# A change to a kernel

A Trainium2 kernel in Tile. Each change is traced through the code before it is run; then its result is given, and at the end why.

## The inputs

From the reference program:

~~~python
D_MODEL = 1024
BATCH = 1
SEQ = 1024
DEPTH = 1
CHUNK = 128
A_GROUPS = 8
A_WIDTH = 512
A_HEAD = A_WIDTH // A_GROUPS
B_WIDTH = 512
CONV_WIDTH = 3
C_WIDTH = 512
POOL_WINDOWS = (2, 4, 8, 16)
C_GROUP = C_WIDTH // len(POOL_WINDOWS)
IN_TOTAL = 3 * A_WIDTH + 4 * B_WIDTH + 2 * C_WIDTH + 3 * D_MODEL
RMS_EPS = 1e-6
LN_EPS = 1e-5
kernel_name = "hybrid_gmlp_shortconv_pool_gated_merge"
_first_inputs = setup_inputs
_narrow_inputs = setup_inputs
_drawn_inputs = setup_inputs
def setup_inputs(seed: int = 0) -> dict:
    key = jax.random.key(seed)
    ks = jax.random.split(key, 20)
    f32 = jnp.float32
    n = lambda k, shape: jax.random.normal(k, shape, dtype=f32)
    return {
        "x": n(ks[0], (BATCH, SEQ, D_MODEL)),
        "norm_g": 1.0 + 0.02 * n(ks[1], (DEPTH, D_MODEL)),
        "w_in": n(ks[2], (DEPTH, D_MODEL, IN_TOTAL)) * D_MODEL ** -0.5,
        "ln_g": 1.0 + 0.02 * n(ks[3], (DEPTH, A_WIDTH)),
        "ln_b": 0.02 * n(ks[4], (DEPTH, A_WIDTH)),
        "w_s": n(ks[5], (DEPTH, A_GROUPS, CHUNK, CHUNK)) * CHUNK ** -0.5,
        "b_s": 1.0 + 0.1 * n(ks[6], (DEPTH, A_GROUPS, CHUNK)),
        "conv_w": n(ks[7], (DEPTH, CONV_WIDTH, B_WIDTH)) * CONV_WIDTH ** -0.5,
        "conv_b": 0.02 * n(ks[8], (DEPTH, B_WIDTH)),
        "w_pool": n(ks[9], (DEPTH, len(POOL_WINDOWS), C_GROUP, C_GROUP)) * C_GROUP ** -0.5,
        "pool_scale": 1.0 + 0.02 * n(ks[10], (DEPTH, C_WIDTH)),
        "w_pa": n(ks[11], (DEPTH, A_WIDTH, D_MODEL)) * A_WIDTH ** -0.5,
        "w_pb": n(ks[12], (DEPTH, B_WIDTH, D_MODEL)) * B_WIDTH ** -0.5,
        "w_pc": n(ks[13], (DEPTH, C_WIDTH, D_MODEL)) * C_WIDTH ** -0.5,
        "w_o": n(ks[14], (DEPTH, D_MODEL, D_MODEL)) * D_MODEL ** -0.5,
        "final_g": 1.0 + 0.02 * n(ks[15], (D_MODEL,)),
    }
def setup_inputs(seed=0):
    import zlib
    import numpy as np
    out = dict(_first_inputs(seed))
    spreads = {}
    factors = {'norm_g': 3.328,
     'ln_g': 8.0,
     'ln_b': 8.0,
     'b_s': 2.889,
     'conv_b': 8.0,
     'pool_scale': 8.0,
     'final_g': 2.862}
    for name, (base, spread) in spreads.items():
        noise = np.random.default_rng([zlib.crc32(name.encode()), seed]).standard_normal(out[name].shape)
        drawn = base * np.exp(spread * noise) if base else spread * noise
        out[name] = __import__('jax').numpy.asarray(drawn.astype(out[name].dtype))
    for name, factor in factors.items():
        out[name] = (out[name] * factor).astype(out[name].dtype)
    return out
def setup_inputs(seed=0):
    out = dict(_narrow_inputs(seed))
    wider = {'ln_g': 11.51,
     'ln_b': 11.61,
     'b_s': 3.97,
     'conv_b': 5.62,
     'pool_scale': 5.78,
     'final_g': 3.22}
    for name, times in wider.items():
        mean = out[name].mean()
        out[name] = (mean + times * (out[name] - mean)).astype(out[name].dtype)
    return out
def setup_inputs(seed=0):
    import zlib
    import numpy as np
    out = dict(_drawn_inputs(seed))
    spreads = {}
    factors = {}
    for name, (base, spread) in spreads.items():
        noise = np.random.default_rng([zlib.crc32(name.encode()), seed]).standard_normal(out[name].shape)
        drawn = base * np.exp(spread * noise) if base else spread * noise
        out[name] = __import__('jax').numpy.asarray(drawn.astype(out[name].dtype))
    for name, factor in factors.items():
        out[name] = (out[name] * factor).astype(out[name].dtype)
    return out
~~~

## The kernel

This version passes the check below.

~~~python
from contextlib import ExitStack
import concourse.bass as bass
import concourse.tile as tile
from concourse import mybir
from concourse.masks import make_identity
from concourse._compat import with_exitstack
F32 = mybir.dt.float32
F32R = mybir.dt.float32r
AF = mybir.ActivationFunctionType
ALU = mybir.AluOpType
P = 128
S = 1024
D = 1024
NT = S // P
KT = D // P
KH = KT // 2
CW = 512
CT = CW // P
HALF = 512
RMS_EPS = 1e-6
LN_EPS = 1e-5
WINDOWS = (2, 4, 8, 16)
PAD = 16
U_V = 0
U_A = 4
U_B = 12
U_C = 28
U_G = 36
U_P = 60
U_O = 72
N_UNITS = 80
PRODUCTS = (("A11", "B11"), ("A12", "B21"), ("S2", "T2"), ("S3", "T3"),
            ("S1", "T1"), ("A22", "T4"), ("S4", "B22"))
BLOCKS = ("A11", "A12", "A22", "S1", "S2", "S3", "S4")
AHEAD = 6
RAW_AHEAD = 12
TOKENS = (0, 4, 1, 5, 2, 6, 3, 7)
@with_exitstack
def hybrid_layer(ctx: ExitStack, tc: tile.TileContext, x, units, ws, wpool, small, b_s, rows, out):
    nc = tc.nc
    const = ctx.enter_context(tc.tile_pool(name="const", bufs=1))
    big = ctx.enter_context(tc.tile_pool(name="big", bufs=1))
    dram = ctx.enter_context(tc.tile_pool(name="dram", bufs=1, space=bass.MemoryType.DRAM))
    psum = ctx.enter_context(tc.tile_pool(name="psum", bufs=8, space=bass.MemoryType.PSUM))
    BUFS = {"h": 14, "wc": 18, "raw": 4, "T": 3, "q": 6, "m": 5}
    def slot(tag, name, shape, dtype=F32):
        return big.tile(list(shape), dtype, name=name, tag=tag, bufs=BUFS[tag])
    def bank(name, shape=(P, HALF)):
        return psum.tile(list(shape), F32, name=name, tag="ps")
    def tsl(i, n=P):
        return slice(i * n, (i + 1) * n)
    def tt(eng, o, a, b, op):
        eng.tensor_tensor(out=o, in0=a, in1=b, op=op)
    def split_to(hi, lo, src, eng=None):
        nc.scalar.copy(out=hi, in_=src)
        tt(eng or nc.vector, lo, src, hi.bitcast(F32), ALU.subtract)
    def mm3(ps, wh, wl, bh, bl, first, last):
        nc.tensor.matmul(ps, lhsT=wh, rhs=bh, start=first, stop=False)
        nc.tensor.matmul(ps, lhsT=wh, rhs=bl, start=False, stop=False)
        nc.tensor.matmul(ps, lhsT=wl, rhs=bh, start=False, stop=last)
    tmp = const.tile([P, 3, 3, NT], F32, name="tmp")
    def rsqrt(src, scale, eps, at, dst=None):
        a, r, t = (tmp[:, at[0], e, at[1]] for e in range(3))
        nc.vector.tensor_scalar(out=a, in0=src, scalar1=scale, scalar2=eps, op0=ALU.mult, op1=ALU.add)
        root = nc.scalar.activation(out=t, in_=a, func=AF.Sqrt)
        nc.vector.reciprocal(out=r, in_=t)
        tt(nc.vector, t, r, r, ALU.mult)
        tt(nc.vector, t, t, a, ALU.mult)
        nc.vector.tensor_scalar(out=t, in0=t, scalar1=-0.5, scalar2=1.5, op0=ALU.mult, op1=ALU.add)
        if dst is not None:
            tt(nc.vector, dst, r, t, ALU.mult)
        return root, r, t
    xs, rawv, wv = {}, {}, {}
    def load_x(i):
        xs[i] = slot("m", f"x{i}", (P, D))
        nc.sync.dma_start(out=xs[i], in_=x[i])
    def load_v(j):
        rawv[j] = slot("raw", f"rawv{j}", (P, 2, CW))
        nc.sync.dma_start(out=rawv[j], in_=units[U_V + j])
    load_x(TOKENS[0])
    sm = const.tile([P, 28], F32, name="sm")
    nc.scalar.dma_start(out=sm, in_=small)
    ng, cw, cb, psc = sm[:, 0:8], sm[:, 8:20], sm[:, 20:24], sm[:, 24:28]
    warm = const.tile([P, 1], F32, name="warm")
    nc.gpsimd.memset(warm, 1.0)
    nc.scalar.activation(out=warm, in_=warm, func=AF.Sqrt)
    ident = const.tile([P, P], F32, name="ident")
    make_identity(nc, ident)
    pw = bank("warm_up", (P, KH, P))
    def keep_warm(n):
        for k in range(n):
            nc.tensor.transpose(out=pw[:, k % KH, :], in_=ident, identity=ident)
    keep_warm(24)
    load_v(0)
    load_x(TOKENS[1])
    for j in range(1, 4):
        load_v(j)
    for n in range(2, 5):
        load_x(TOKENS[n])
    bst = const.tile([P, CT, P], F32, name="bst")
    for half in range(2):
        nc.sync.dma_start(out=bst[64 * half:64 * half + 64], in_=b_s[half:half + 1].broadcast_to([64, CT, P]))
    cinv = const.tile([P, PAD], F32, name="cinv")
    for t in range(PAD):
        nc.gpsimd.memset(cinv[:, t:t + 1], 1.0 / (t + 1))
    norms = const.tile([P, 4, NT], F32, name="norms")
    mv = const.tile([P, NT, 2], F32, name="mv")
    stats = const.tile([P, NT, 6], F32, name="stats")
    hb = {}
    for name in BLOCKS:
        hb[name] = tuple(slot("h", f"{name}{c}", (P, KH, HALF), F32R) for c in "hl")
    v_dram = dram.tile([P, NT, CW], F32, name="v_dram")
    def norm(n):
        i = TOKENS[n]
        if i not in xs:
            load_x(i)
        ss = norms[:, 0, i:i + 1]
        junk = bank(f"sq{i}")
        for half in range(2):
            nc.scalar.activation(out=junk, in_=xs[i][:, tsl(half, HALF)], func=AF.Square,
                                 accum_out=norms[:, 2 + half, i:i + 1])
        tt(nc.vector, ss, norms[:, 2, i:i + 1], norms[:, 3, i:i + 1], ALU.add)
        roots[n], r, t = rsqrt(ss, 1.0 / D, RMS_EPS, (0, slice(i, i + 1)))
        nc.vector.tensor_scalar(out=xs[i], in0=xs[i], scalar1=r, scalar2=t, op0=ALU.mult, op1=ALU.mult)
    fs, parts, roots = {}, {}, {}
    def transposed(n):
        i = TOKENS[n]
        at = tsl(i % 4)
        for half in range(2):
            pt = bank(f"pt{i}_{half}", (P, KH, P))
            for k in range(KH):
                nc.tensor.transpose(out=pt[:, k, :], in_=xs[i][:, tsl(half * KH + k)], identity=ident)
            f = slot("q", f"f{i}_{half}", (P, KH, P))
            tt(nc.vector, f, pt, ng[:, tsl(half, KH)].unsqueeze(2).to_broadcast([P, KH, P]), ALU.mult)
            fs[i, half] = f
            if i >= 4 and half == 0:
                hi = slot("q", f"A21h{i}", (P, KH, P), F32R)
                lo = slot("q", f"A21l{i}", (P, KH, P), F32R)
            else:
                hi, lo = hb[("A11", "A12", None, "A22")[2 * (i // 4) + half]]
                hi, lo = hi[:, :, at], lo[:, :, at]
            split_to(hi, lo, f)
            parts[i, half] = (hi, lo)
    def project_v(n):
        i = TOKENS[n]
        pv = bank(f"pv{i}")
        for k in range(KT):
            if k == 2 and n + 1 < NT:
                transposed(n + 1)
                if n % 2 == 0:
                    combine(i)
            hi, lo = parts[i, k // KH]
            mm3(pv, hi[:, k % KH, :], lo[:, k % KH, :], wv[k][0], wv[k][1], k == 0, k == KT - 1)
        return pv
    def combine(i):
        at = tsl(i)
        f11, f12, f21, f22 = fs[i, 0], fs[i, 1], fs[i + 4, 0], fs[i + 4, 1]
        s = {}
        for name, a, b, op in (("S1", f21, f22, ALU.add), ("S2", "S1", f11, ALU.subtract),
                               ("S3", f11, f21, ALU.subtract), ("S4", f12, "S2", ALU.subtract)):
            s[name] = slot("T", f"{name}_{i}", (P, KH, P))
            tt(nc.gpsimd, s[name], s.get(a, a) if isinstance(a, str) else a, s[b] if isinstance(b, str) else b, op)
            hi, lo = hb[name]
            split_to(hi[:, :, at], lo[:, :, at], s[name], nc.vector if name == "S1" else nc.gpsimd)
    def gelu_v(i, pv):
        gv = slot("wc", f"gv{i}", (P, CW))
        with tc.issue_after(roots[NT - 1].ins):
            nc.scalar.activation(out=gv, in_=pv, func=AF.Gelu_apprx_tanh)
        nc.vector.bn_stats(out=stats[:, i, :], in_=gv)
        nc.vector.bn_aggr(out=mv[:, i, :], in_=stats[:, i, :])
        nc.sync.dma_start(out=v_dram[:, i, :], in_=gv)
    def split_v(k, hi_on, lo_on):
        wv[k] = (slot("wc", f"wvh{k}", (P, CW), F32R), slot("wc", f"wvl{k}", (P, CW), F32R))
        src = rawv[k // 2][:, k % 2, :]
        if hi_on is nc.scalar:
            hi_on.copy(out=wv[k][0], in_=src)
        else:
            hi_on.tensor_copy(out=wv[k][0], in_=src)
        tt(lo_on, wv[k][1], src, wv[k][0].bitcast(F32), ALU.subtract)
    norm(0)
    for k in range(2):
        split_v(k, nc.scalar, nc.gpsimd)
    transposed(0)
    keep_warm(10)
    norm(1)
    split_v(2, nc.scalar, nc.gpsimd)
    split_v(3, nc.scalar, nc.gpsimd)
    for k in range(4, KT):
        split_v(k, nc.vector, nc.gpsimd)
    pairs = []
    for kind, j in (("g", 0), ("g", 1), ("g", 2), ("a", 0), ("g", 3), ("a", 1), ("g", 4), ("a", 2), ("g", 5), ("a", 3)):
        u = (U_G if kind == "g" else U_A) + 2 * j
        pairs.append((kind, j, (u, u + 1)))
    for j in range(4):
        pairs.append(("b", j, (U_B + 4 * j, U_B + 4 * j + 1)))
        pairs.append(("bz", j, (U_B + 4 * j + 2, U_B + 4 * j + 3)))
    for j in range(4):
        pairs.append(("c", j, (U_C + 2 * j, U_C + 2 * j + 1)))
        pairs.append(("g", 6 + j, (U_G + 12 + 2 * j, U_G + 13 + 2 * j)))
    for j in range(10, 12):
        pairs.append(("g", j, (U_G + 2 * j, U_G + 2 * j + 1)))
    NP = 7 * len(pairs)
    raw, T, comb = {}, {}, {}
    def load_raw(u):
        if u not in raw:
            raw[u] = slot("raw", f"raw{u}", (P, 2, HALF))
            nc.sync.dma_start(out=raw[u], in_=units[u])
    def prep(n):
        p, r = divmod(n, 7)
        u0, u1 = pairs[p][2]
        load_raw(u0)
        load_raw(u1)
        b = {"B11": raw[u0][:, 0, :], "B21": raw[u0][:, 1, :], "B12": raw[u1][:, 0, :], "B22": raw[u1][:, 1, :]}
        def add(name, i0, i1):
            t = slot("T", f"{name}_p{p}", (P, HALF))
            tt(nc.gpsimd, t, b[i0] if i0 in b else T[p, i0], b[i1] if i1 in b else T[p, i1], ALU.subtract)
            T[p, name] = t
        name = PRODUCTS[r][1]
        if r == 2:
            add("T1", "B12", "B11")
            add("T2", "B22", "T1")
        elif r == 3:
            add("T3", "B22", "B12")
        elif r == 5:
            add("T4", "B21", "T2")
        src = b[name] if name in b else T[p, name]
        hi = slot("wc", f"ch{n}", (P, HALF), F32R)
        lo = slot("wc", f"cl{n}", (P, HALF), F32R)
        split_to(hi, lo, src)
        comb[n] = (hi, lo)
    prepped = [0]
    def ahead(n):
        while prepped[0] < min(n + AHEAD + 1, NP):
            prep(prepped[0])
            prepped[0] += 1
        m = n + RAW_AHEAD
        if m < NP:
            for u in pairs[m // 7][2]:
                load_raw(u)
    def product(n):
        ahead(n)
        ah, al = hb[PRODUCTS[n % 7][0]]
        wh, wl = comb.pop(n)
        ps = bank(f"p{n}")
        for k in range(KH):
            mm3(ps, wh[:, tsl(k)], wl[:, tsl(k)], ah[:, k, :], al[:, k, :], k == 0, k == KH - 1)
        return ps
    pend = []
    for n, i in enumerate(TOKENS):
        if n + 2 < NT:
            norm(n + 2)
        pend.append((i, project_v(n)))
        if n >= 5:
            gelu_v(*pend.pop(0))
    ahead(-1)
    for a in pend:
        gelu_v(*a)
    lr = const.tile([P, NT], F32, name="lr")
    rsqrt(mv[:, :, 1], 1.0, LN_EPS, (2, slice(0, NT)), lr)
    gates = [dram.tile([P, S], F32, name=f"gate{n}") for n in range(24)]
    ys = [[dram.tile([P, S], F32, name=f"y{b}_{j}") for j in range(CT)] for b in range(3)]
    def spatial(j):
        wsr = slot("q", f"wsr{j}", (P, 2, P))
        nc.scalar.dma_start(out=wsr, in_=ws[:, 2 * j:2 * j + 2, :])
        nc.gpsimd.affine_select(out=wsr, in_=wsr, pattern=[[0, 2], [1, P]], compare_op=ALU.is_ge, fill=0.0,
                                base=0, channel_multiplier=-1)
        wss = slot("q", f"wss{j}", (P, 2, 2 * P), F32R)
        src = wsr.rearrange("p g t -> p (g t)")
        split_to(wss[:, 0, :], wss[:, 1, :], src)
        lnr = slot("q", f"lnr{j}", (P, 2, P))
        for r in range(2):
            lo = r * CW + j * P
            nc.scalar.dma_start(out=lnr[:, r, :], in_=rows[0:1, lo:lo + P].broadcast_to([P, P]))
        vr = slot("m", f"vr{j}", (P, NT, P))
        nc.sync.dma_start(out=vr, in_=v_dram[:, :, tsl(j)])
        return wss, lnr, vr
    def spatial_norm(j, wss, lnr, vr):
        for i in range(NT):
            nc.vector.tensor_scalar(out=vr[:, i, :], in0=vr[:, i, :], scalar1=mv[:, i, 0:1], scalar2=lr[:, i:i + 1],
                                    op0=ALU.subtract, op1=ALU.mult)
        tt(nc.gpsimd, vr, vr, lnr[:, 0:1, :].to_broadcast([P, NT, P]), ALU.mult)
        tt(nc.gpsimd, vr, vr, lnr[:, 1:2, :].to_broadcast([P, NT, P]), ALU.add)
        vh = slot("m", f"vh{j}", (P, NT, P), F32R)
        vl = slot("m", f"vl{j}", (P, NT, P), F32R)
        split_to(vh, vl, vr)
        return wss, vh, vl
    def spatial_mm(j, wss, vh, vl):
        sgt = slot("m", f"sgt{j}", (P, NT, P))
        for i in range(0, NT, 2):
            ps = bank(f"sg{j}_{i}", (P, 2, 2, P))
            for e in range(2):
                mm3(ps[:, e].rearrange("p g t -> p (g t)"), vh[:, i + e, :], vl[:, i + e, :], wss[:, 0, :], wss[:, 1, :], True, True)
            for g in range(2):
                pr = slice(64 * g, 64 * g + 64)
                tt(nc.vector, sgt[pr, i:i + 2, :], ps[pr, :, g, :], bst[pr, j:j + 1, :].to_broadcast([64, 2, P]), ALU.add)
        return sgt.rearrange("p n t -> p (n t)")
    wpt = {}
    def pool_weights(j):
        wr = slot("q", f"wpr{j}", (P, P))
        nc.sync.dma_start(out=wr, in_=wpool[:, j, :])
        w = slot("q", f"wp{j}", (P, 2, P), F32R)
        split_to(w[:, 0, :], w[:, 1, :], wr)
        wpt[j] = w
    def pooled(j, xc):
        win = WINDOWS[j]
        bufs = [slot("m", f"pl{j}_{e}", (P, S)) for e in range(2)]
        cur, lag, n = xc, 1, 0
        while lag < win:
            nxt = bufs[n % 2]
            nc.gpsimd.tensor_copy(out=nxt[:, :lag], in_=cur[:, :lag])
            tt(nc.vector, nxt[:, lag:], cur[:, lag:], cur[:, :S - lag], ALU.add)
            cur, lag, n = nxt, 2 * lag, n + 1
        oth = bufs[n % 2]
        e = win - 1
        nc.vector.scalar_tensor_tensor(out=oth[:, e:], in0=cur[:, e:], scalar=1.0 / win, in1=xc[:, e:],
                                       op0=ALU.mult, op1=ALU.subtract)
        tt(nc.vector, oth[:, :e], cur[:, :e], cinv[:, :e], ALU.mult)
        tt(nc.vector, oth[:, :e], oth[:, :e], xc[:, :e], ALU.subtract)
        ph = slot("m", f"ph{j}", (P, S), F32R)
        pl = slot("m", f"pw{j}", (P, S), F32R)
        split_to(ph, pl, oth)
        return ph, pl
    def pool_mm(j, ph, pl, sz):
        w = wpt[j]
        for h in range(2):
            ps = bank(f"pp{j}_{h}")
            mm3(ps, w[:, 0, :], w[:, 1, :], ph[:, tsl(h, HALF)], pl[:, tsl(h, HALF)], True, True)
            nc.vector.scalar_tensor_tensor(out=sz[:, tsl(h, HALF)], in0=ps, scalar=psc[:, j:j + 1], in1=sz[:, tsl(h, HALF)],
                                           op0=ALU.mult, op1=ALU.mult)
        nc.sync.dma_start(out=ys[2][j], in_=sz)
    lohalf, hihalf = slice(0, HALF), slice(HALF, S)
    FUNCS = {"g": (AF.Sigmoid, AF.Sigmoid), "a": (AF.Gelu_apprx_tanh, AF.Silu), "b": (None, None),
             "bz": (None, AF.Silu), "c": (None, AF.Silu)}
    conv = {}
    late = None
    sp = None
    for p, (kind, j, _) in enumerate(pairs):
        n0 = 7 * p
        nxt = pairs[p + 1] if p + 1 < len(pairs) else (None, None)
        if kind == "a":
            sgt = spatial_mm(j, *sp)
        f0, f1 = FUNCS[kind]
        o0 = slot("m", f"o0_{p}", (P, S))
        o1 = slot("m", f"o1_{p}", (P, S))
        def block(o, half, ps, part, func):
            dst = o[:, half]
            tt(nc.vector, dst, ps, part, ALU.add)
            if func:
                nc.scalar.activation(out=dst, in_=dst, func=func)
        s1 = slot("q", f"s1_{p}", (P, HALF))
        u2 = slot("q", f"u2_{p}", (P, HALF))
        u3 = slot("q", f"u3_{p}", (P, HALF))
        nc.scalar.copy(out=s1, in_=product(n0))
        if nxt[0] == "a":
            sp = spatial(nxt[1])
        block(o0, lohalf, product(n0 + 1), s1, f0)
        tt(nc.vector, u2, product(n0 + 2), s1, ALU.add)
        if late is not None:
            late()
            late = None
        tt(nc.vector, u3, product(n0 + 3), u2, ALU.add)
        if nxt[0] == "a":
            sp = spatial_norm(nxt[1], *sp)
        ps = product(n0 + 4)
        block(o1, hihalf, ps, u3, f1)
        tt(nc.vector, u2, ps, u2, ALU.add)
        block(o0, hihalf, product(n0 + 5), u3, f0)
        if kind == "g":
            nc.scalar.dma_start(out=gates[2 * j], in_=o0)
        block(o1, lohalf, product(n0 + 6), u2, f1)
        if kind == "g":
            nc.scalar.dma_start(out=gates[2 * j + 1], in_=o1)
        elif kind == "a":
            tt(nc.gpsimd, o0, o0, o1, ALU.mult)
            tt(nc.gpsimd, o0, o0, sgt, ALU.mult)
            nc.sync.dma_start(out=ys[0][j], in_=o0)
        elif kind == "b":
            tt(nc.gpsimd, o1, o0, o1, ALU.mult)
            a = slot("m", f"a{j}", (P, S))
            nc.vector.tensor_scalar(out=a, in0=o1, scalar1=cw[:, 3 * j + 2:3 * j + 3], scalar2=cb[:, j:j + 1],
                                    op0=ALU.mult, op1=ALU.add)
            for lag in (1, 2):
                nc.vector.scalar_tensor_tensor(out=a[:, lag:], in0=o1[:, :S - lag],
                                               scalar=cw[:, 3 * j + 2 - lag:3 * j + 3 - lag],
                                               in1=a[:, lag:], op0=ALU.mult, op1=ALU.add)
            conv[j] = a
        elif kind == "bz":
            a = conv[j]
            tt(nc.gpsimd, a, a, o0, ALU.mult)
            tt(nc.gpsimd, a, a, o1, ALU.mult)
            nc.sync.dma_start(out=ys[1][j], in_=a)
        elif kind == "c":
            pool_weights(j)
            ph, pl = pooled(j, o0)
            late = lambda j=j, ph=ph, pl=pl, o1=o1: pool_mm(j, ph, pl, o1)
    raws_p, wps = {}, {}
    ORDER = [d // 2 + KH * (d % 2) for d in range(KT)]
    def prep_p(n):
        if n >= 24 or n in wps:
            return
        b, e = divmod(n, 8)
        u = U_P + 4 * b + e // 2
        if u not in raws_p:
            raws_p[u] = slot("raw", f"rawp{u}", (P, 2, HALF))
            nc.sync.dma_start(out=raws_p[u], in_=units[u])
        hi = slot("wc", f"ph{n}_", (P, HALF), F32R)
        lo = slot("wc", f"pl{n}_", (P, HALF), F32R)
        split_to(hi, lo, raws_p[u][:, e % 2, :])
        wps[n] = (hi, lo)
    yt = {}
    def load_y(b):
        t = [(slot("h", f"yh{b}_{h}", (P, CT, HALF), F32R), slot("h", f"yl{b}_{h}", (P, CT, HALF), F32R)) for h in range(2)]
        for c in range(CT):
            r = slot("m", f"yr{b}_{c}", (P, S))
            nc.sync.dma_start(out=r, in_=ys[b][c])
            for h in range(2):
                split_to(t[h][0][:, c, :], t[h][1][:, c, :], r[:, tsl(h, HALF)])
        yt[b] = t
    right, staged, quad = {}, {}, {}
    def right_tiles(n):
        if n < 20:
            if n % 2 == 0:
                quad[n // 2] = slot("h", f"rq{n}", (P, 2, 2, HALF), F32R)
            t = quad[n // 2]
            return t[:, n % 2, 0, :], t[:, n % 2, 1, :]
        if n in (24, 25):
            return tuple(slot("wc", f"r{c}{n}", (P, HALF), F32R) for c in "hl")
        if n == 26:
            return tuple(slot("q", f"r{c}{n}", (P, HALF), F32R) for c in "hl")
        t = slot("raw" if n < 24 else "m", f"r{n}", (P, 2, HALF), F32R)
        return t[:, 0, :], t[:, 1, :]
    def prep_right(n):
        k, r = divmod(n, 7)
        if k not in staged:
            staged[k] = [slot("raw" if k < 3 else "m", f"rawo{k}_{e}", (P, 2, HALF)) for e in range(2)]
            for e in range(2):
                nc.sync.dma_start(out=staged[k][e], in_=units[U_O + k + KH * e])
        lo_k, hi_k = staged[k]
        b = {"B11": lo_k[:, 0, :], "B12": lo_k[:, 1, :], "B21": hi_k[:, 0, :], "B22": hi_k[:, 1, :]}
        name = PRODUCTS[r][1]
        def add(name, i0, i1):
            T["o", k, name] = t = slot("T", f"{name}_o{k}", (P, HALF))
            tt(nc.gpsimd, t, b[i0] if i0 in b else T["o", k, i0], b[i1] if i1 in b else T["o", k, i1], ALU.subtract)
        if r == 2:
            add("T1", "B12", "B11")
            add("T2", "B22", "T1")
        elif r == 3:
            add("T3", "B22", "B12")
        elif r == 5:
            add("T4", "B21", "T2")
        hi, lo = right_tiles(n)
        split_to(hi, lo, b[name] if name in b else T["o", k, name])
        right[n] = (hi, lo)
    merged = {}
    left, sums = {}, {}
    PAIRS = NT // 2
    def prep_left(t, r, ks):
        name = PRODUCTS[r][0]
        if (t, r) not in left:
            left[t, r] = tuple(slot("wc", f"a{c}{t}_{r}", (P, KH, P), F32R) for c in "hl")
        def block(k, a, c):
            return merged[k][:, c, tsl(2 * t + a)]
        def add(name, k, i0, i1, op):
            if (t, name) not in sums:
                sums[t, name] = slot("T" if t else "q", f"{name}_a{t}", (P, KH, P))
            tt(nc.gpsimd, sums[t, name][:, k, :], i0, i1, op)
        for k in ks:
            if r == 2:
                add("S1", k, block(k, 1, 0), block(k, 1, 1), ALU.add)
                add("S2", k, sums[t, "S1"][:, k, :], block(k, 0, 0), ALU.subtract)
            elif r == 3:
                add("S3", k, block(k, 0, 0), block(k, 1, 0), ALU.subtract)
            elif r == 6:
                add("S4", k, block(k, 0, 1), sums[t, "S2"][:, k, :], ALU.subtract)
        hi, lo = left[t, r]
        if name[0] == "S":
            kk = slice(ks[0], ks[-1] + 1)
            split_to(hi[:, kk, :], lo[:, kk, :], sums[t, name][:, kk, :])
        else:
            for k in ks:
                split_to(hi[:, k, :], lo[:, k, :], block(k, int(name[1]) - 1, int(name[2]) - 1))
    for n in range(2):
        prep_p(n)
    load_y(0)
    rights = 0
    for b in range(3):
        for e, d in enumerate(ORDER):
            n = 8 * b + e
            gt = slot("m", f"gt{n}", (P, S))
            nc.sync.dma_start(out=gt, in_=gates[8 * b + d])
            for q in range(n, n + (3 if b < 2 else 2)):
                prep_p(q)
            if e == 2 and b < 2:
                load_y(b + 1)
            if b == 2 and e >= 2:
                for _ in range(2):
                    prep_right(rights)
                    rights += 1
            wh, wl = wps.pop(n)
            py = [bank(f"py{n}_{h}") for h in range(2)]
            for c in range(CT):
                for w, s in ((wh, 0), (wh, 1), (wl, 0)):
                    for h in range(2):
                        nc.tensor.matmul(py[h], lhsT=w[:, tsl(c)], rhs=yt[b][h][s][:, c, :],
                                         start=c == 0 and w is wh and s == 0, stop=c == CT - 1 and w is wl)
            if b == 0 and e % 2 == 0:
                merged[e // 2] = slot("h", f"mg{e}", (P, 2, S))
            mg = merged[e // 2][:, e % 2, :]
            for h in range(2):
                hs = tsl(h, HALF)
                tt(nc.vector, mg[:, hs] if b == 0 else gt[:, hs], py[h], gt[:, hs], ALU.mult)
            if b:
                tt(nc.gpsimd if b == 1 else nc.vector, mg, mg, gt, ALU.add)
            if b == 2 and e % 2:
                for r in range(7):
                    prep_left(0, r, [e // 2])
    while rights < 28:
        prep_right(rights)
        rights += 1
    fg = slot("m", "fg", (P, D))
    nc.scalar.dma_start(out=fg, in_=rows[0:1, 1024:2048].broadcast_to([P, D]))
    def out_product(t, r, ps, ks, c0=0, c1=HALF):
        ah, al = left[t, r]
        for k in ks:
            bh, bl = right[7 * k + r]
            mm3(ps, ah[:, k, :], al[:, k, :], bh[:, c0:c1], bl[:, c0:c1], k == 0, k == KH - 1)
    res = {}
    def load_res(i):
        if i < NT:
            res[i] = slot("m", f"res{i}", (P, D))
            nc.sync.dma_start(out=res[i], in_=x[i])
    load_res(0)
    load_res(1)
    for t in range(PAIRS):
        i0, i1 = 2 * t, 2 * t + 1
        last = t == PAIRS - 1
        load_res(i1 + 2)
        ps = {}
        if t == 0:
            for r in range(7):
                ps[r] = bank(f"po{t}_{r}")
            for k in range(KH):
                for r in range(7):
                    out_product(t, r, ps[r], [k])
        def product_of(r):
            if t:
                ps[r] = bank(f"po{t}_{r}")
                out_product(t, r, ps[r], range(KH))
            return ps[r]
        def plus(i, c0, part):
            o = res[i][:, c0:c0 + HALF]
            tt(nc.gpsimd, o, o, part, ALU.add)
        def finish(i, q, c0, c1, psum_in, also=None):
            o, acc = res[i][:, c0:c1], norms[:, q, i:i + 1]
            tt(nc.vector, o, psum_in, o, ALU.add)
            if also is not None:
                tt(nc.vector, also, psum_in, also, ALU.add)
            nc.scalar.activation(out=psum_in, in_=o, func=AF.Square, accum_out=acc)
            if q:
                tt(nc.vector, norms[:, 0, i:i + 1], norms[:, 0, i:i + 1], acc, ALU.add)
            if i == NT - 2:
                tt(nc.vector if q else nc.gpsimd, o, o, fg[:, c0:c1], ALU.mult)
        def store(i):
            rs = norms[:, 3, i:i + 1]
            _, r_, t_ = rsqrt(norms[:, 0, i:i + 1], 1.0 / D, RMS_EPS, (1, slice(i, i + 1)), None if i == NT - 2 else rs)
            o = res[i]
            if i == NT - 1:
                nc.scalar.mul(out=o[:, HALF:], in_=o[:, HALF:], mul=rs)
            for h in range(2):
                hs = tsl(h, HALF)
                if i == NT - 1:
                    if h:
                        tt(nc.gpsimd, o[:, hs], o[:, hs], fg[:, hs], ALU.mult)
                    else:
                        nc.vector.scalar_tensor_tensor(out=o[:, hs], in0=o[:, hs], scalar=rs, in1=fg[:, hs],
                                                       op0=ALU.mult, op1=ALU.mult)
                    nc.sync.dma_start(out=out[i][:, hs], in_=o[:, hs])
                elif i == NT - 2:
                    nc.vector.tensor_scalar(out=o[:, hs], in0=o[:, hs], scalar1=r_, scalar2=t_, op0=ALU.mult, op1=ALU.mult)
                    (nc.scalar if h else nc.sync).dma_start(out=out[i][:, hs], in_=o[:, hs])
                else:
                    nc.vector.scalar_tensor_tensor(out=o[:, hs], in0=o[:, hs], scalar=rs, in1=fg[:, hs],
                                                   op0=ALU.mult, op1=ALU.mult)
            if i < NT - 2:
                nc.sync.dma_start(out=out[i], in_=o)
        def ahead_left(r):
            if not last:
                prep_left(t + 1, r, range(KH))
        s1 = slot("q", f"os1_{t}", (P, HALF))
        u2 = slot("q", f"ou2_{t}", (P, HALF))
        u3 = slot("q", f"ou3_{t}", (P, HALF))
        nc.scalar.copy(out=s1, in_=product_of(0))
        ahead_left(0)
        tt(nc.vector, u2, product_of(2), s1, ALU.add)
        plus(i0, 0, s1)
        tt(nc.vector, u3, product_of(3), u2, ALU.add)
        plus(i1, HALF, u3)
        plus(i1, 0, u3)
        ahead_left(2)
        ahead_left(3)
        p5 = product_of(4)
        finish(i1, 0, HALF, D, p5, u2)
        ahead_left(4)
        plus(i0, HALF, u2)
        finish(i1, 1, 0, HALF, product_of(5))
        ahead_left(5)
        store(i1)
        load_res(i0 + 2)
        finish(i0, 0, 0, HALF, product_of(1))
        ahead_left(1)
        if last:
            for q, (c0, c1) in enumerate(((0, 256), (256, HALF))):
                pl = bank(f"pl{q}")[:, :c1 - c0]
                out_product(t, 6, pl, range(KH), c0, c1)
                finish(i0, 1 + q, HALF + c0, HALF + c1, pl)
        else:
            finish(i0, 1, HALF, D, product_of(6))
        ahead_left(6)
        store(i0)
_INS = ["x", "units", "ws", "wpool", "small", "b_s", "rows"]
def _layout(x, norm_g, w_in, ln_g, ln_b, w_s, b_s, conv_w, conv_b, w_pool,
            pool_scale, w_pa, w_pb, w_pc, w_o, final_g):
    import numpy as np
    w = np.asarray(w_in)[0]
    def cols(lo):
        return w[:, lo:lo + P].reshape(KT, P, P).transpose(1, 0, 2).reshape(1, P, 1024)
    parts = [w[:, 512:1024].reshape(4, 2, P, CW).transpose(0, 2, 1, 3).reshape(4, P, 1024)]
    for j in range(CT):
        parts += [cols(base + j * P) for base in (0, 1024)]
    for j in range(CT):
        parts += [cols(base + j * P) for base in (2560, 1536, 2048, 3072)]
    for j in range(CT):
        parts += [cols(base + j * P) for base in (3584, 4096)]
    parts += [cols(4608 + j * P) for j in range(3 * KT)]
    for wp in (w_pa, w_pb, w_pc):
        t = np.asarray(wp)[0].reshape(CT, P, 2, 4, P).transpose(3, 1, 2, 0, 4)
        parts.append(t.reshape(4, P, 1024))
    parts.append(np.asarray(w_o)[0].reshape(KT, P, D))
    return {
        "x": np.asarray(x).reshape(NT, P, D),
        "units": np.concatenate(parts, axis=0),
        "ws": np.asarray(w_s)[0].transpose(2, 0, 1),
        "wpool": np.asarray(w_pool)[0].transpose(1, 0, 2),
        "b_s": np.asarray(b_s)[0].reshape(CT, 2, P).transpose(1, 0, 2),
        "small": np.concatenate([
            np.asarray(norm_g)[0].reshape(KT, P).T,
            np.asarray(conv_w)[0].reshape(3, CT, P).transpose(2, 1, 0).reshape(P, 3 * CT),
            np.asarray(conv_b)[0].reshape(CT, P).T,
            np.asarray(pool_scale)[0].reshape(CT, P).T,
        ], axis=1),
        "rows": np.concatenate([np.asarray(ln_g)[0], np.asarray(ln_b)[0], np.asarray(final_g)])[None, :],
    }
def kernel(**inputs):
    import numpy as np
    import concourse.bacc as bacc
    from concourse.bass_utils import run_bass_kernel_spmd
    laid = {k: np.ascontiguousarray(v) for k, v in _layout(**inputs).items()}
    nc = bacc.Bacc("TRN2", target_bir_lowering=False, num_devices=1)
    arrays, args = {}, []
    for name in _INS:
        a = laid[name]
        arrays[f"in_{name}_dram"] = a
        args.append(nc.dram_tensor(f"in_{name}_dram", a.shape, mybir.dt.from_np(a.dtype), kind="ExternalInput").ap())
    o = nc.dram_tensor("out_dram", (NT, P, D), F32, kind="ExternalOutput").ap()
    with tile.TileContext(nc, schedule_with_timeline_sim=True) as tc:
        hybrid_layer(tc, *args, o)
    r = run_bass_kernel_spmd(nc, [arrays], core_ids=[0])
    return np.asarray(r.results[0]["out_dram"]).reshape(1, S, D)
~~~

## The check

Each version is built for the chip and then run in the instruction-level simulator with its race detector on. The run must end, and the outputs must be finite and agree with the reference within bounds. A version can fail by a data race, a semaphore race, a deadlock, NaN or inf, wrong values, a read of memory that it has not written, or a refusal by the build. The simulator fills memory that was never written with NaN and refuses most reads of bytes that still belong to an earlier tile. Tile gives a tile its slot at its first write; tiles of one tag take their slots in the order in which the code first writes them, while other ready work may be reordered; a deadlock over slots is found when the kernel is built.

## Change 1, to the kernel above

~~~diff
--- before.py
+++ after.py
@@ -42,7 +42,7 @@
     big = ctx.enter_context(tc.tile_pool(name="big", bufs=1))
     dram = ctx.enter_context(tc.tile_pool(name="dram", bufs=1, space=bass.MemoryType.DRAM))
     psum = ctx.enter_context(tc.tile_pool(name="psum", bufs=8, space=bass.MemoryType.PSUM))
-    BUFS = {"h": 14, "wc": 18, "raw": 4, "T": 3, "q": 6, "m": 5}
+    BUFS = {"h": 14, "wc": 18, "raw": 3, "T": 3, "q": 6, "m": 5}
     def slot(tag, name, shape, dtype=F32):
         return big.tile(list(shape), dtype, name=name, tag=tag, bufs=BUFS[tag])
     def bank(name, shape=(P, HALF)):
~~~

### Trace

1. One hunk: in `BUFS` the entry `"raw": 4` becomes `"raw": 3`. It touches only tiles made with `slot("raw", ...)`: `rawv{j}`, `raw{u}`, `rawp{u}`, `rawo{k}_{e}` for k < 3, and `r{n}` for the `n < 24` arm of `right_tiles`. Shapes stay [128, 2, 512], 4 KiB per partition. No index, bank or other tag changes, and the pool shrinks, so space is no issue.

2. Start: `load_v(0..3)` first-writes four tiles into three slots. Does `rawv3` ever get one? It needs `rawv0` released, whose readers are `split_v(0)` and `split_v(1)`. These write `wvh0` to `wvl1`, four of 18 "wc" slots, and read only `rawv0`. The ScalarE work ahead of them, `norm(0)`, reads the x tile loaded first of all. Nothing here waits on `rawv3`, so it is merely late.

3. Before the projection loop: `ahead(-1)` runs `prep(0)` to `prep(5)`, loading the two units of pair 0, then with m = 11 loads the two of pair 1. The second unit of pair 1 needs the first unit of pair 0, last read by `add("T4", "B21", "T2")` at r = 5. That is `prep(5)`, already issued. Closed.

4. Middle trip, pair q: at product n = 7q+2, m = 7q+14 asks for both units of pair q+2, with prep done up to 7q+8 (pair q+1, r = 1). Slots: both units of pair q+1, then u0 of q+2. Its u1 waits for u0 of q+1, released at prep 7(q+1)+5, called by product 7q+6. Does that prep depend on a DMA queued behind the waiting load? Its "wc" slots (nine hi/lo pairs) come from product 7q+3, and its T4 takes a slot freed by T1 in the same pair. The only sync DMA between in the code is the `ys[2][j]` store of `late()`; the T4 chain does not read it. The load is delayed, not blocked for ever. The last pair has no successor.

5. Output projections: one `rawp` tile serves two n. At b = 2, e = 2, `staged[0]` holds two slots; the unit for n = 18, 19 has been read by then, so n = 20's unit takes the third at e = 3. It is done at e = 4 (`prep_p(21)`), and n = 22's unit follows at e = 5. `staged[1]` enters after `prep_right(6)` has read `staged[0]`. Three slots are enough here.

6. Right operands: `if n < 20` covers quads in "h"; `slot("raw" if n < 24 else "m", f"r{n}", ...)` covers n = 20, 21, 22, 23. That is four raw tiles. With `staged[2]` in two slots, r20 takes the third; after `prep_right(20)` r21 and r22 take the two staged slots (`staged[3]` lies in "m"). What does r23 take?

7. It needs a release among r20, r21, r22. They are read by `bh, bl = right[7 * k + r]` for every t: r20 is k = 2, r = 6; r21 is k = 3, r = 0; r22 is k = 3, r = 1. The last readers stand at t = 3. So r23 cannot be written until some t = 3 product has run.

8. r23 is k = 3, r = 2, read by `out_product(t, r, ps[r], [k])` at t = 0. Could the t = 3 products run first through reordering? Bank `po0_2` cannot finish without r23, so `u2` at t = 0 is never formed. `u3` then stalls, holding `po0_3`; `finish(i1, ...)` waits on `plus` of u3, holding `po0_4` and `po0_5`; `po0_6` waits on `plus(i0, HALF, u2)`. Five of eight banks are held for ever. The same five at t = 1 would need ten, and banks are first written in code order, so t = 3 never gets a bank. No reordering opens this.

9. The cycle: r23's split waits for the t = 3 matmul readers; these wait for PSUM banks; the banks wait for products that read r23. With four slots, r20 to r23 occupied one each and no release was needed, which accounts for the old constant exactly.

10. Ranking: steps 2 to 5 only delay loads. Step 7 is certain on every schedule, and as slot allocation happens at build, it should be met there as a slot deadlock before any value is computed. Forecast: deadlock over the "raw" slots at r23.

Verdict before the run: it deadlocks (chance of passing: 2 in 100).

### Result

The version deadlocked.

~~~text
DeadlockException: Deadlock detected!
Tile r23_6479 (needed by I-6480, InstTensorCopy from kernel.py::55) is waiting for a slot of tag 'raw' of pool 'big' (bufs=3); all of that tag's slots are held by r20_6462, r21_6469, r22_6472.
Tile res2_6673 (needed by I-6674, InstDMACopy from kernel.py::531) is waiting for a slot of tag 'm' of pool 'big' (bufs=5); all of that tag's slots are held by fg_6501, r27_6498, res0_6503, res1_6505, res3_6507.
Tile S3_a1_6635 (needed by I-6636, InstTensorTensor from kernel.py::53) is waiting for a slot of tag 'T' of pool 'big' (bufs=3); all of that tag's slots are held by S1_a1_6621, S2_a1_6623, T2_o3_6477.
If the tiles on a line above must be live at the same time, raise bufs= for their tag or give some of them another tag.
  line 665, in kernel: with tile.TileContext(nc, schedule_with_timeline_sim=True) as tc:
~~~

## Trying a fix

Steps 6 to 9 found this fault. The message's I-6480 is the copy that first writes `r23`; its three "raw" holders are `r20`, `r21` and `r22`, matching bufs=3. `res2` and `S3_a1` wait downstream. `r23` needs another 4 KiB slot, and "m" can spare one of its `res` slots.

~~~diff
--- before.py
+++ after.py
@@ -428,5 +428,5 @@
         if n == 26:
             return tuple(slot("q", f"r{c}{n}", (P, HALF), F32R) for c in "hl")
-        t = slot("raw" if n < 24 else "m", f"r{n}", (P, 2, HALF), F32R)
+        t = slot("raw" if n < 23 else "m", f"r{n}", (P, 2, HALF), F32R)
         return t[:, 0, :], t[:, 1, :]
     def prep_right(n):
@@ -535,5 +535,4 @@
         i0, i1 = 2 * t, 2 * t + 1
         last = t == PAIRS - 1
-        load_res(i1 + 2)
         ps = {}
         if t == 0:
@@ -606,5 +605,5 @@
         ahead_left(5)
         store(i1)
-        load_res(i0 + 2)
+        load_res(i1 + 2)
         finish(i0, 0, 0, HALF, product_of(1))
         ahead_left(1)
@@ -618,4 +617,5 @@
         ahead_left(6)
         store(i0)
+        load_res(i0 + 2)
 _INS = ["x", "units", "ws", "wpool", "small", "b_s", "rows"]
 def _layout(x, norm_g, w_in, ln_g, ln_b, w_s, b_s, conv_w, conv_b, w_pool,
~~~

"raw" ends with `r20` to `r22`. In "m", `r23`, `r27` and `fg` leave two slots for `res`; while the right operands are made, two `rawo3` tiles, `r23`, `r27` and `fg` make exactly five. Each later `res` load now stands after the store that frees its slot, so no load waits on later code. No tag grows. The risk is a slot wait behind `r23` that the first deadlock hid; the recount finds none. Chance of passing: 90 in 100.

The patched version passed the check.

The pass confirms that three "raw" slots carry the whole kernel in the simulator; the patched version was not run on a chip. It cures the fault and keeps `"raw": 3`. It gives up some overlap: `r23` takes an "m" slot, so `res3` waits for the store of `res1`. No run tested the moved loads apart from the `right_tiles` line, so that the moves are needed is not proven.

## Why change 1 failed

The rule comes from the message and the check's slot rule: a tile whose tag has all its `bufs` slots held waits for a release, and the build cannot finish if every such release depends on that tile.

Before the change `"raw": 4` protected the line `t = slot("raw" if n < 24 else "m", f"r{n}", (P, 2, HALF), F32R)`: the four tiles that it sends to "raw" could stay live together through every t.

On a chip. The build stops while the instructions are being ordered, so no program exists and nothing reaches a chip.

The trace in hindsight. The forecast was right, by the right cause. Steps 6 to 8 decided it, and a recount of step 8 confirms five stuck banks (`po0_2` to `po0_6`).

Step 9 is false in "no release was needed": with four slots, releases of earlier "raw" tiles are still needed, since `rawo2_1`, which r20's split reads, still holds a slot when r20 is written. What four slots spare is the release of r20, r21 or r22 for r23. Step 6 is loose on one point: it treats both `staged[2]` tiles as held until `prep_right(20)`, but `rawo2_0` is last read by the T3 of `prep_right(17)`; the count of four tiles is unchanged. Step 4 is loose in naming T1 as the tile whose slot T4 takes: T3 is last read at r = 3, one `prep` before the last read of T1 at r = 4, so T4 need not wait for T1. Its conclusion stands.

The build's report settles the doubt over reordering in step 8. The patched version passed with three "raw" slots, which bears out steps 2 to 5: the smaller count causes no deadlock at those places.

To carry over. When a change lowers a tag's `bufs`, count the tiles of that tag that must be live together, taking the last reader of each from the outermost loop that reads it, as `r20` to `r23` are read in every t.
